# A change to a kernel

A Trainium2 kernel in Tile for eight cores. Each change is traced through the code before it is run; then its result is given, and at the end why.

## The inputs

From the reference program:

~~~python
D_MODEL = 1024
BATCH = 1
SEQ = 512
DEPTH = 2
HEAD_DIM = 64
A_HEADS = 8
A_WIDTH = A_HEADS * HEAD_DIM
DILATED_PATTERNS = ((128, 1), (512, 4), (2048, 16))
DIL_BLOCK = 128
DIFF_HEADS = 4
DIFF_QK_WIDTH = 2 * DIFF_HEADS * HEAD_DIM
DIFF_V_DIM = 2 * HEAD_DIM
DIFF_V_WIDTH = DIFF_HEADS * DIFF_V_DIM
Q_BLOCK = 128
ATT_IN_WIDTH = 3 * A_WIDTH + 2 * DIFF_QK_WIDTH + DIFF_V_WIDTH
ATT_MIX_WIDTH = A_WIDTH + DIFF_V_WIDTH
ROPE_THETA = 10000.0
HGRN_EXPAND = 128
HGRN_HEADS = D_MODEL // HGRN_EXPAND
HGRN_KEY_DIM = HGRN_EXPAND
HGRN_VAL_DIM = D_MODEL // HGRN_HEADS
HGRN_FORGET_WIDTH = HGRN_HEADS * HGRN_KEY_DIM
HGRN_VAL_WIDTH = HGRN_HEADS * HGRN_VAL_DIM
REC_IN_WIDTH = 2 * HGRN_FORGET_WIDTH + 2 * HGRN_VAL_WIDTH
REC_MIX_WIDTH = HGRN_VAL_WIDTH
HGRN_CHUNK = 64
FFN_HIDDEN = (8 * D_MODEL + 3 * 256 - 1) // (3 * 256) * 256
N_ATT_LAYERS = (DEPTH + 1) // 2
N_REC_LAYERS = DEPTH // 2
NORM_EPS = 1e-6
NEG_INF = -1e30
_drawn_inputs = setup_float32
def setup_float32(seed: int = 0) -> dict:
    key = jax.random.key(0)
    ks = jax.random.split(key, 12)
    def dense(k, shape, fan_in):
        return jax.random.normal(k, shape, jnp.float32) * fan_in ** -0.5
    x = jax.random.normal(ks[0], (BATCH, SEQ, D_MODEL), jnp.float32)
    norm_gains = 1.0 + 0.05 * jax.random.normal(ks[1], (DEPTH, 4, D_MODEL), jnp.float32)
    att_w_in = dense(ks[2], (N_ATT_LAYERS, D_MODEL, ATT_IN_WIDTH), D_MODEL)
    att_lambda = 0.1 * jax.random.normal(ks[3], (N_ATT_LAYERS, 4, HEAD_DIM), jnp.float32)
    att_subln = 1.0 + 0.05 * jax.random.normal(ks[4], (N_ATT_LAYERS, DIFF_V_DIM), jnp.float32)
    att_w_out = dense(ks[5], (N_ATT_LAYERS, ATT_MIX_WIDTH, D_MODEL), ATT_MIX_WIDTH)
    rec_w_in = dense(ks[6], (N_REC_LAYERS, D_MODEL, REC_IN_WIDTH), D_MODEL)
    rec_lower_bounds = 0.5 * jax.random.normal(ks[7], (N_REC_LAYERS, HGRN_FORGET_WIDTH), jnp.float32)
    rec_gnorm = 1.0 + 0.05 * jax.random.normal(ks[8], (N_REC_LAYERS, HGRN_VAL_DIM), jnp.float32)
    rec_w_out = dense(ks[9], (N_REC_LAYERS, REC_MIX_WIDTH, D_MODEL), REC_MIX_WIDTH)
    ffn_w_in = dense(ks[10], (DEPTH, D_MODEL, 2 * FFN_HIDDEN), D_MODEL)
    ffn_w_out = dense(ks[11], (DEPTH, FFN_HIDDEN, D_MODEL), FFN_HIDDEN)
    return {'x': x, 'norm_gains': norm_gains, 'att_w_in': att_w_in, 'att_lambda': att_lambda,
            'att_subln': att_subln, 'att_w_out': att_w_out, 'rec_w_in': rec_w_in,
            'rec_lower_bounds': rec_lower_bounds, 'rec_gnorm': rec_gnorm, 'rec_w_out': rec_w_out,
            'ffn_w_in': ffn_w_in, 'ffn_w_out': ffn_w_out}
def setup_float32(seed=0):
    import zlib
    import numpy as np
    out = dict(_drawn_inputs(seed))
    spreads = {}
    factors = {'att_lambda': 6.858}
    for name, (base, spread) in spreads.items():
        noise = np.random.default_rng([zlib.crc32(name.encode()), seed]).standard_normal(out[name].shape)
        drawn = base * np.exp(spread * noise) if base else spread * noise
        out[name] = jnp.asarray(drawn.astype(out[name].dtype))
    for name, factor in factors.items():
        out[name] = (out[name] * factor).astype(out[name].dtype)
    return out
def setup_inputs():
    return {k: jnp.asarray(v).astype(jnp.bfloat16) for k, v in setup_float32(0).items()}
~~~

## The kernel

This version passes the check below. Parts that the changes do not touch are left out, as marked.

~~~python
import math
from collections import defaultdict
from contextlib import ExitStack
import ml_dtypes
import numpy as np
from concourse import mybir
import concourse.bass as bass
from concourse.kernels.custom_comms.mesh import tile_mesh_einops_device
A = mybir.AluOpType
F = mybir.ActivationFunctionType
X = mybir.AxisListType.X
BF = mybir.dt.bfloat16
F32 = mybir.dt.float32
RG = [list(range(8))]
EPS = 1e-6
LAMBDA_INIT = 0.8 - 0.6 * math.exp(-0.3 * 0)
NEG = -30000.0
def input_shard_spec():
    eight = ("core_a", "core_b", "hbm")
    return {
        "att_w_out": (None, eight, None),
        "rec_w_out": (None, eight, None),
        "ffn_w_out": (None, eight, None),
    }
def bf(a):
    return np.ascontiguousarray(np.asarray(a, np.float32).astype(ml_dtypes.bfloat16))
# ... lines 27 to 48 left out
def rope_tables():
    inv = 10000.0 ** (-np.arange(0, 64, 2, dtype=np.float32) / 64)
    ang = np.arange(512, dtype=np.float32)[None, :] * inv[:, None]
    cos = np.tile(np.cos(ang), (4, 1))
    sin = np.tile(np.sin(ang), (4, 1))
    tab = np.stack([cos, sin], axis=1)
    rot = np.zeros((128, 128), np.float32)
    for base in (0, 64):
        for i in range(32):
            rot[base + 32 + i, base + i] = -1.0
            rot[base + i, base + 32 + i] = 1.0
    return bf(tab), rot
def level_masks():
    s = (np.arange(128) % 32)[:, None]
    t = np.arange(32)[None, :]
    out = np.zeros((128, 6, 2, 32), np.float32)
    for n, half in enumerate((16, 8, 4, 2, 1)):
        same = (s // (2 * half)) == (t // (2 * half))
        out[:, n, :, :] = (same & (s % (2 * half) < half) & (t % (2 * half) >= half))[:, None, :]
    out[:, 5, :, :] = (s == t)[:, None, :]
    return bf(out.reshape(128, 384))
class Weave:
    HOP = 170.0
    LAG = 300.0
    def __init__(self, filler):
        self.filler = filler
        self.clk = defaultdict(float)
        self.end = {}
        self.inst = {}
        self.threads = []
        self.banks = [(0.0, i) for i in range(7)]
        self.seq = 0
        self.cur = None
    def spawn(self, gen, prio=None):
        if prio is None:
            prio = self.cur[2] if self.cur else 0.0
        t = [gen, None, prio, self.seq]
        self.seq += 1
        self.threads.append(t)
        self.advance(t, None)
    def advance(self, t, val):
        outer, self.cur = self.cur, t
        try:
            t[1] = t[0].send(val)
        except StopIteration:
            self.threads.remove(t)
        self.cur = outer
    def start(self, req):
        eng, dur, needs, key, fn = req
        at = self.clk[eng]
# ... lines 99 to 116 left out
    def run(self):
        while self.threads:
            best = None
            for t in self.threads:
                at = self.start(t[1])
                if at is None:
                    continue
                rank = (at + self.LAG * t[2], t[3])
                if best is None or rank < best[0]:
                    best = (rank, t, at)
            assert best is not None, [t[1][:4] for t in self.threads]
            _, t, at = best
            eng, dur, needs, key, fn = t[1]
            if eng == "BANK":
                self.banks.sort()
                val = self.banks.pop(0)[1]
            else:
                if eng == "PE":
                    self.warm(at - self.clk[eng])
                val = fn()
                self.clk[eng] = at + (0.0 if eng == "SP" else dur)
                if key:
                    self.end[key] = (eng, at + dur)
                    self.inst[key] = val
            self.advance(t, val)
    def warm(self, gap):
        for _ in range(int((gap - 150.0) / 140.0)):
            self.filler()
    def release(self, h, bank, key):
        self.banks.append((self.end[key][1] + self.HOP, bank))
def kernel(tc, ins, outs):
    nc = tc.nc
    ET = mybir.EngineType
    with tc.manual_schedule(engines={ET.PE, ET.Activation, ET.DVE, ET.SP}):
        emit(tc, nc, ins, outs[0])
def emit(tc, nc, ins, out):
    P2 = 256
    W = Weave(lambda: None)
    def PE(n, needs, key, fn):
        return ("PE", n * 0.515, needs, key, fn)
    def ACT(n, needs, key, fn):
        return ("ACT", 90 + 0.76 * n, needs, key, fn)
    def DVE(n, needs, key, fn, rate=1.04):
        return ("DVE", 65 + rate * n, needs, key, fn)
# ... lines 161 to 169 left out
    with ExitStack() as es:
        wp = es.enter_context(tc.sbuf_pool(name="wp", bufs=1))
        sp = es.enter_context(tc.sbuf_pool(name="sp", bufs=1))
        xp = es.enter_context(tc.sbuf_pool(name="xp", bufs=1))
        pp = es.enter_context(tc.psum_pool(name="pp", bufs=1))
        def bank(h):
            return ("BANK", 0.0, [], None, None)
        def ps(b, shape, dt=F32):
            return pp.tile(list(shape), dt, name=f"b{b}", tag=f"b{b}", bufs=1)
        def after(dma, key):
            if key is not None:
                tc.add_manual_dep(dma.ins, W.inst[key].ins.name,
                                  mybir.DependencyInfo(mybir.DependencyClass.Sync, mybir.DependencyReason.DATA),
                                  reason="load order")
            return dma
        def load(key, out_ap, in_ap, dep=None):
            after(nc.sync.dma_start(out=out_ap, in_=in_ap), dep)
        rope = wp.tile([128, 2, 512], BF, name="rope")
        sq = wp.tile([128, 2, 128], BF, name="sq")
# ... lines 189 to 191 left out
        rows = wp.tile([66, 128], BF, name="rows")
# ... lines 193 to 197 left out
        xs = wp.tile([64, 1024], BF, name="xs")
        for h in range(2):
            nc.sync.dma_start(out=xs[h * 32:h * 32 + 32, :], in_=x_in[0, bass.ds(pid * 32 + h * 256, 32), :])
        watt = wp.tile([128, 8, 384], BF, name="watt")
        wv = ins["att_w_in"][0].rearrange("(c p) n -> p c n", p=128)
        base = (pid // 4) * 1536 + (pid % 4) * 128
        def load_att(g, dep=None):
            load(None, watt[:, :, g * 128:(g + 1) * 128], wv[:, :, bass.ds(base + g * 512, 128)], dep)
# ... lines 206 to 208 left out
        eps = wp.tile([128, 1], F32, name="eps")
        nc.vector.memset(eps[:], EPS)
        one1024 = wp.tile([128, 128], BF, name="one1024")
        nc.vector.memset(one1024[:], 1.0 / 1024)
        one128 = wp.tile([128, 128], BF, name="one128")
        nc.vector.memset(one128[:], 1.0 / 128)
        zero = wp.tile([128, 256], F32, name="zero")
        nc.vector.memset(zero[:], 0.0)
        ATs = []
        for h in range(2):
            t = wp.tile([128, 3, 128], BF, name=f"AT{h}")
            nc.gpsimd.memset(t[:], 0.0)
            ATs.append(t)
        junk_w = wp.tile([128, 128], BF, name="junk_w")
        nc.vector.memset(junk_w[:], 0.0)
        junk_x = wp.tile([128, 512], BF, name="junk_x")
        nc.vector.memset(junk_x[:], 0.0)
        junk = pp.tile([128, 512], F32, name="b7", tag="b7", bufs=1)
        def filler(n=256):
            nc.tensor.matmul(junk[:, 0:n], lhsT=junk_w[:], rhs=junk_x[:, 0:n], start=True, stop=True)
        W.filler = filler
        for _ in range(7):
            filler(512)
        def rsqrt(dst, src, bias):
            nc.scalar.activation(dst, src, F.Ln, bias=bias)
            return nc.scalar.activation(dst, dst, F.Exp, scale=-0.5)
        def allgather(h, own):
            t = xp.tile([128, 8, 8, 32], BF, name="hT", tag=f"hT{h}", bufs=1)
            tile_mesh_einops_device(tc, t[:].rearrange("p r c t -> p r (c t)"), own[:].rearrange("p c t -> p (c t)"),
                                    repeat="R p f -> S p R f", replica_groups=RG, stream=f"s{h}")
            return t
        def alltoall(h, send):
            t = xp.tile([128, 8, 256], BF, name="rv", tag=f"rv{h}", bufs=1)
            tile_mesh_einops_device(tc, t[:], send[:].rearrange("p s c t -> p s (c t)"),
                                    rearrange="R p S f -> S p R f", replica_groups=RG, stream=f"s{h}")
            return t
        gps = ps(1, [128, 66], BF)
        nc.tensor.transpose(gps[:, 0:66], rows[:], ident[0:66, 0:66])
        gT = wp.tile([128, 66], F32, name="gT")
        nc.vector.tensor_copy(gT[:], gps[:, 0:66])
        def gain(l, i, n=32):
            o = (l * 4 + i) * 8
            return gT[:, o:o + 8].unsqueeze(2).broadcast_to([128, 8, n])
# ... lines 252 to 254 left out
        xs2 = sp.tile([128, 8, 64], BF, name="xs2")
# ... lines 256 to 258 left out
        for h in range(2):
            t = sp.tile([128, 8, 32], F32, name="xg", tag=f"xg{h}")
            nc.vector.tensor_tensor(t[:], xps[:, :, h * 32:h * 32 + 32], gain(0, 0), op=A.mult)
            xg0.append(t)
        st = ps(2, [128, 64])
        for c in range(8):
            nc.tensor.matmul(st[:], lhsT=one1024[:], rhs=xs2[:, c, :], start=(c == 0), stop=(c == 7))
        r0 = sp.tile([128, 64], F32, name="r0")
        rsqrt(r0[:], st[:], eps[:])
        for h in range(2):
            own = sp.tile([128, 8, 32], BF, name="own", tag=f"own{h}")
# ... lines 270 to 272 left out
        for h in range(2):
            t = xp.tile([128, 8, 32], F32, name="xT", tag=f"xT{h}", bufs=2)
# ... lines 275 to 278 left out
        T = 12000.0
# ... lines 280 to 287 left out
        wide = wp.tile([128, 1024], BF, name="wide")
        load(None, wide[:], wide_d[bass.ds(pid // 4, 1), :, :].rearrange("a p f -> p (a f)"), "own1")
        narrow = wp.tile([128, 4], F32, name="narrow")
        load(None, narrow[:], narrow_d[bass.ds(pid // 4, 1), :, :].rearrange("a p f -> p (a f)"))
        lamp = wp.tile([128, 4, 64], BF, name="lamp")
        load(None, lamp[:].rearrange("p a b -> p (a b)"), ins["att_lambda"].rearrange("a b c -> a (b c)").broadcast_to([128, 256]))
        watto = wp.tile([128, 1024], BF, name="watto")
        load(None, watto[:], ins["att_w_out"][0])
        wfi = [wp.tile([128, 8, 2, 352], BF, name=f"wfi{l}") for l in range(2)]
        wfo = [wp.tile([128, 3, 1024], BF, name=f"wfo{l}") for l in range(2)]
        wrec = wp.tile([128, 8, 4, 128], BF, name="wrec")
        wreco = wp.tile([128, 1024], BF, name="wreco")
        lmask = wp.tile([128, 384], BF, name="lmask")
        def load_ffn_in(l, g, dep=None):
            v = ins["ffn_w_in"][l].rearrange("(c p) n -> p c n", p=128)
            load(None, wfi[l][:, :, g, :], v[:, :, bass.ds(pid * 352 + g * 2816, 352)], dep)
        def load_ffn_out(l, dep=None):
            src = ins["ffn_w_out"][l]
            load(None, wfo[l][:, 0:2, :], src[0:256, :].rearrange("(a p) n -> p a n", p=128), dep)
            load(None, wfo[l][0:96, 2, :], src[256:352, :])
        def load_rec(g, dep=None):
            rv = ins["rec_w_in"][0].rearrange("(c p) n -> p c n", p=128)
            load(None, wrec[:, :, g, :], rv[:, :, bass.ds(pid * 128 + g * 1024, 128)], dep)
        def loader():
            def step(dur, keys, fn):
                return ("DMA", dur, keys, None, fn)
# ... lines 314 to 322 left out
            def small():
                load(None, wreco[:], ins["rec_w_out"][0])
                load(None, lmask[:], lm_d[:])
# ... lines 326 to 328 left out
        nlam = wp.tile([128, 1], F32, name="nlam")
        cB = wp.tile([128, 128], F32, name="cB")
        cA = wide[:, 512:640]
        stw = wide[:, 896:1024]
        gv = wp.tile([128, 1], F32, name="gv")
        def att_params():
            lpr = sp.tile([128, 2, 64], F32, name="lpr")
            lv = lamp[:].rearrange("p (a b) c -> p a b c", b=2)
            ls2 = sp.tile([128, 2], F32, name="ls2")
            def first():
                nc.vector.tensor_tensor(lpr[:], lv[:, :, 0, :], lv[:, :, 1, :], op=A.mult)
                return nc.vector.tensor_reduce(ls2[:], lpr[:], axis=X, op=A.add)
            yield DVE(256, ["qT0"], "lp", first)
            yield ACT(2, ["lp"], "lpe", lambda: nc.scalar.activation(ls2[:], ls2[:], F.Exp))
            def second():
                nc.vector.tensor_tensor(nlam[:], ls2[:, 1:2], ls2[:, 0:1], op=A.subtract)
                nc.vector.tensor_scalar(nlam[:], nlam[:], -LAMBDA_INIT, None, op0=A.add)
                return nc.vector.scalar_tensor_tensor(cB[:], wide[:, 640:768], nlam[:], wide[:, 768:896], op0=A.mult, op1=A.add)
# ... lines 347 to 349 left out
        qT = wp.tile([128, 512], BF, name="qT")
        kT = wp.tile([128, 512], BF, name="kT")
        VA = wp.tile([128, 4, 128], BF, name="VA")
        VB = wp.tile([128, 4, 128], BF, name="VB")
        PT = wp.tile([128, 2, 4, 512], BF, name="PT")
        def project(dst, key, wcol, h, needs):
            for part in range(2):
                def go(part=part):
                    for k in range(part * 4, part * 4 + 4):
                        r = nc.tensor.matmul(dst, lhsT=wcol(k), rhs=hT[h][:, :, k, :], start=(k == 0), stop=(k == 7))
                    return r
                yield PE(1024, needs, key if part else key + "'", go)
        def att_rope(h, g, src, qb):
# ... lines 363 to 365 left out
            qs = sp.tile([128, P2], BF, name="qs", tag=f"qs{h}", bufs=2)
            t1 = sp.tile([128, P2], BF, name="t1", tag=f"t1{h}", bufs=2)
            t2 = sp.tile([128, P2], BF, name="t2", tag=f"t2{h}", bufs=2)
# ... lines 369 to 378 left out
        def to_tokens(h, src, b, needs, key):
            vs = sp.tile([128, P2], BF, name="vs", tag=f"vs{h}")
            yield ACT(256, needs, key + "s", lambda: nc.scalar.copy(vs[:], src))
            W.release(h, b, key + "s")
            b2 = yield bank(h)
            vp = ps(b2, [128, 2, 128], BF)
            def go():
                for j in range(2):
                    r = nc.tensor.transpose(vp[:, j, :], vs[:, j * 128:(j + 1) * 128], ident)
                return r
            yield PE(256, [key + "s"], key + "t", go)
            return vp, b2
        def att_v(h, src, b):
            vp, b2 = yield from to_tokens(h, src, b, [f"v{h}"], f"v{h}")
            yield DVE(256, [f"v{h}t"], f"VA{h}", lambda: nc.vector.tensor_tensor(
                VA[:, 2 * h:2 * h + 2, :], vp[:], cA.unsqueeze(1).broadcast_to([128, 2, 128]), op=A.mult))
            yield DVE(256, [f"v{h}t", "cB"], f"VB{h}", lambda: nc.vector.tensor_tensor(
                VB[:, 2 * h:2 * h + 2, :], vp[:], cB[:].unsqueeze(1).broadcast_to([128, 2, 128]), op=A.mult))
            W.release(h, b2, f"VB{h}")
        def unit(b, i):
# ... lines 399 to 402 left out
            S = ps(bs, [128, 512])
            pr = slice(i * 64, i * 64 + 64)
            def scores():
                nc.tensor.matmul(S[:, 0:n], lhsT=ident, rhs=wide[:, (3 - b) * 128:512], start=True, stop=False)
                return nc.tensor.matmul(S[:, 0:n], lhsT=qT[pr, b * 128:(b + 1) * 128], rhs=kT[pr, 0:n], start=False, stop=True)
            yield PE(2 * n, ["wide", f"qT{h}"] + [f"kT{x}" for x in range(h + 1)], "S" + k, scores)
            nm = sp.tile([128, 1], F32, name="nm", tag="nm" + k)
            yield DVE(n, ["S" + k], "nm" + k, lambda: nc.vector.tensor_reduce(nm[:], S[:, 0:n], axis=X, op=A.max, negate=True))
            Pm = sp.tile([128, 512], BF, name="Pm", tag=f"Pm{h}", bufs=3)
            rs = sp.tile([128, 1], F32, name="rs", tag="rs" + k)
            yield ACT(1.1 * n + 200, ["nm" + k], "Pm" + k,
                      lambda: nc.scalar.activation(Pm[:, 0:n], S[:, 0:n], F.Exp, bias=nm[:], accum_out=rs[:]))
            W.release(h, bs, "Pm" + k)
            def scale():
                nc.vector.reciprocal(rs[:], rs[:])
                return nc.vector.tensor_scalar(Pm[:, 0:n], Pm[:, 0:n], rs[:], None, op0=A.mult)
# ... lines 419 to 421 left out
            def turn():
                for kb in range(b + 1):
                    r = nc.tensor.transpose(tp[:, kb, :], Pm[:, kb * 128:(kb + 1) * 128], ident)
                return r
# ... lines 426 to 433 left out
        def attention(h):
# ... lines 435 to 448 left out
            O = ps(b, [128, 2, P2])
            def pv():
                for i in range(2):
                    V_ = VA if i == 0 else VB
                    for kb in range(2 * h + 2):
                        q0 = max(kb, 2 * h)
                        r = nc.tensor.matmul(O[:, 0, (q0 - 2 * h) * 128:256], lhsT=V_[:, kb, :],
                                             rhs=PT[:, i, kb, q0 * 128:(h + 1) * 256],
                                             start=(i == 0 and kb == 0), stop=(i == 1 and kb == 2 * h + 1))
                return r
# ... lines 459 to 463 left out
        def normed(h, key, O, b, ones, bias, val, valkey, gvec):
            s2 = sp.tile([128, P2], BF, name="s2", tag=f"s2{h}")
# ... lines 466 to 469 left out
            r = sp.tile([128, P2], F32, name="r", tag=f"r{h}")
            yield ACT(950, [key + ".st"], key + ".r", lambda: rsqrt(r[:], st[:], bias))
            W.release(h, b2, key + ".r")
            mx = sp.tile([128, P2], BF, name="mx", tag=f"mx{h}")
# ... lines 474 to 477 left out
        def out_proj(h, tag, lhs, rhs, ks, needs):
            send = xp.tile([128, 8, 8, 32], BF, name="send", tag=f"send{h}", bufs=1)
            def column(c2):
                b = yield bank(h)
                t = ps(b, [128, 2, P2])
                last = len(ks) - 1
                for n in range(last + 1):
                    def mm(n=n):
                        for cc in range(2):
                            c = c2 * 2 + cc
                            r = nc.tensor.matmul(t[:, cc, :], lhsT=lhs(n, c)[0:ks[n]], rhs=rhs(n)[0:ks[n]],
                                                 start=(n == 0 and cc == 0), stop=(n == last and cc == 1))
                        return r
                    yield PE(512, needs[n], f"{tag}.{c2}.{n}", mm)
                dst = send[:, :, c2 * 2:c2 * 2 + 2, :].rearrange("p s c t -> p c s t")
                src = t[:].rearrange("p c (s t) -> p c s t", t=32)
                if c2 % 2 == 0:
                    yield DVE(512, [f"{tag}.{c2}.{last}"], f"{tag}.{c2}.e", lambda: nc.vector.tensor_copy(dst, src))
                else:
                    yield ACT(512, [f"{tag}.{c2}.{last}"], f"{tag}.{c2}.e", lambda: nc.scalar.copy(dst, src))
                W.release(h, b, f"{tag}.{c2}.e")
            for c2 in range(4):
                W.spawn(column(c2))
            keys = [f"{tag}.{c2}.e" for c2 in range(4)]
            rv = yield ("DMA", 1456.0, keys, f"{tag}.rv", lambda: alltoall(h, send))
            W.inst[f"{tag}.sent"] = W.inst[f"{tag}.3.e"]
            W.end[f"{tag}.sent"] = W.end[f"{tag}.3.e"]
            rvs[h] = rv
        rvs = [None, None]
        def boundary(h, tag, l, i, nxt):
# ... lines 508 to 512 left out
            def total():
                for R in range(8):
                    r = nc.tensor.matmul(m, lhsT=ident, rhs=rv[:, R, :], start=(R == 0), stop=(R == 7))
                return r
            yield PE(2048, [f"{tag}.rv"], k + "m", total)
            s2 = sp.tile([128, 8, 32], BF, name="bs2", tag=f"bs2{h}", bufs=2)
            mg = sp.tile([128, 8, 32], F32, name="mg", tag=f"mg{h}")
            yield ACT(256, [k + "m"], k + "s", lambda: nc.scalar.activation(s2[:].rearrange("p c t -> p (c t)"), m, F.Square))
            yield DVE(256, [k + "m"], k + "g", lambda: nc.vector.tensor_tensor(mg[:], m.rearrange("p (c t) -> p c t", t=32), gain(l, i), op=A.mult))
            def stat(s2, need, key):
                b = yield bank(h)
                st = ps(b, [128, 32])
                def go():
                    for c in range(8):
                        r = nc.tensor.matmul(st[:], lhsT=one1024[:], rhs=s2[:, c, :], start=(c == 0), stop=(c == 7))
                    return r
                yield PE(512, [need], key + "'", go)
                r = sp.tile([128, 32], F32, name="br", tag=f"br{h}", bufs=2)
                yield ACT(460, [key + "'"], key, lambda: rsqrt(r[:], st[:], eps[:]))
                W.release(h, b, key)
                return r[:].unsqueeze(1).broadcast_to([128, 8, 32])
            W.release(h, b, k + "g")
            r1 = yield from stat(s2, k + "s", k + "r1")
            xn = xp.tile([128, 8, 32], F32, name="xT", tag=f"xT{h}", bufs=2)
            def update():
                nc.vector.tensor_tensor(mg[:], mg[:], r1, op=A.mult)
                return nc.vector.tensor_tensor(xn[:], xT[h][:], mg[:], op=A.add)
            yield DVE(700, [k + "r1", k + "g"], k + "x", update)
# ... lines 541 to 543 left out
            s2b = sp.tile([128, 8, 32], BF, name="bs2", tag=f"bs2{h}", bufs=2)
            yield ACT(256, [k + "x"], k + "s2", lambda: nc.scalar.activation(s2b[:], xn[:], F.Square))
            xg = sp.tile([128, 8, 32], F32, name="xg", tag=f"xg{h}")
            nl, ni = (l, 2) if i == 1 else (l + 1, 0)
            yield DVE(256, [k + "x"], k + "xg", lambda: nc.vector.tensor_tensor(xg[:], xn[:], gain(nl, ni), op=A.mult))
            r2 = yield from stat(s2b, k + "s2", k + "r2")
            own = sp.tile([128, 8, 32], BF, name="own", tag=f"own{h}")
            yield DVE(256, [k + "r2", k + "xg"], k + "own", lambda: nc.vector.tensor_tensor(own[:], xg[:], r2, op=A.mult))
            hT[h] = yield ("DMA", 1456.0, [k + "own"], nxt, lambda: allgather(h, own))
        NK = [128, 128, 96]
        def silu_parts(h, src, need, key, w=128):
            gc = sp.tile([128, P2], F32, name="gc", tag=f"gc{h}", bufs=2)
            e = sp.tile([128, P2], F32, name="fe", tag=f"fe{h}", bufs=2)
            sg = sp.tile([128, P2], BF, name="sg", tag=f"sg{h}", bufs=3)
            yield DVE(256, [need], key + "c", lambda: nc.vector.tensor_scalar(gc[0:w], src, -40.0, None, op0=A.max))
            yield ACT(256, [key + "c"], key + "1", lambda: nc.scalar.activation(e[0:w], gc[0:w], F.Exp, scale=-1.0))
            yield ACT(256, [key + "1"], key + "2", lambda: nc.scalar.activation(e[0:w], e[0:w], F.Ln, bias=1.0))
            yield ACT(256, [key + "2"], key + "s", lambda: nc.scalar.activation(sg[0:w], e[0:w], F.Exp, scale=-1.0))
            return gc, sg
        def ffn(h, l):
            tag = f"ffn{l}{h}"
            hid = sp.tile([128, 3, P2], BF, name="hid", tag=f"hid{h}")
            def glu(n, w, gu, b):
                k = f"{tag}.g{n}"
                gc, sg = yield from silu_parts(h, gu[0:w, 0, :], k + "0", k, w)
                gm = sp.tile([128, P2], BF, name="gm", tag=f"gm{h}", bufs=3)
                yield DVE(256, [k + "up", k + "c"], k + "m", lambda: nc.vector.tensor_tensor(gm[0:w], gu[0:w, 1, :], gc[0:w], op=A.mult))
                W.release(h, b, k + "m")
                yield DVE(256, [k + "m", k + "s"], k + "hid", lambda: nc.vector.tensor_tensor(hid[0:w, n, :], gm[0:w], sg[0:w], op=A.mult), 0.53)
            gus = {}
            for n, g in ((0, 0), (1, 0), (0, 1), (2, 0), (1, 1), (2, 1)):
# ... lines 575 to 582 left out
                if g == 0:
                    W.spawn(glu(n, w, gus[n], b))
            yield from out_proj(h, tag, lambda n, c: wfo[l][:, n, c * 128:(c + 1) * 128], lambda n: hid[:, n, :], NK,
                                [[f"{tag}.g{n}hid"] for n in range(3)])
        V = wp.tile([128, 4, 128], BF, name="V")
        saved = {}
        def rec(h):
            K = f"rec{h}."
            e = sp.tile([128, P2], F32, name="re", tag=f"re{h}", bufs=1)
            ls = sp.tile([128, P2], F32, name="rls", tag=f"rls{h}", bufs=1)
            bc = xp.tile([128, P2], F32, name="bc", tag=f"bc{h}")
            kk = sp.tile([128, P2], F32, name="kk", tag=f"kk{h}", bufs=1)
            bk = xp.tile([128, P2], F32, name="bk", tag=f"bk{h}")
            kx = sp.tile([128, P2], BF, name="kx", tag=f"kx{h}", bufs=1)
            ff = sp.tile([128, P2], BF, name="ff", tag=f"ff{h}", bufs=1)
            qx = sp.tile([128, P2], BF, name="qx", tag=f"qx{h}", bufs=1)
            D = sp.tile([128, 7, P2], F32, name="D", tag="D", bufs=1)
            E = sp.tile([128, 7, P2], BF, name="E", tag=f"E{h}", bufs=1)
            QE = sp.tile([128, 8, P2], BF, name="QE", tag="QE", bufs=1)
            gate = sp.tile([128, P2], BF, name="gate", tag=f"gate{h}", bufs=1)
            saved[h] = (bc, bk)
            groups = [(0, 3), (3, 5), (5, 7)]
            def fchain(fp, b):
                yield ACT(256, [K + "f"], K + "e0", lambda: nc.scalar.activation(e[:], fp[:], F.Abs))
                yield ACT(256, [K + "e0"], K + "e1", lambda: nc.scalar.activation(e[:], e[:], F.Exp, scale=-1.0))
                yield ACT(256, [K + "e1"], K + "e2", lambda: nc.scalar.activation(e[:], e[:], F.Ln, bias=1.0))
                yield DVE(256, [K + "e2"], K + "ls", lambda: nc.vector.scalar_tensor_tensor(ls[:], fp[:], 0.0, e[:], op0=A.min, op1=A.subtract))
                init = 0.0 if h == 0 else saved[0][0][:, P2 - 1:P2]
                yield DVE(500, [K + "ls"] + (["rec0.b"] if h else []), K + "b",
                          lambda: nc.vector.tensor_tensor_scan(bc[:], ls[:], zero[:], init, op0=A.add, op1=A.add))
                yield DVE(256, [K + "ls"], K + "kk", lambda: nc.vector.tensor_tensor(kk[:], ls[:], fp[:], op=A.subtract))
                W.release(h, b, K + "kk")
                yield DVE(256, [K + "b", K + "kk"], K + "bk", lambda: nc.vector.tensor_tensor(bk[:], bc[:], kk[:], op=A.subtract))
                W.spawn(keys())
                for gi, (n0, n1) in enumerate(groups):
                    for n in range(n0, n1):
                        half = 128 >> n
                        w2 = 2 * half
                        bv = bc[:].rearrange("p (a w) -> p a w", w=w2)
                        bkv = bk[:].rearrange("p (a w) -> p a w", w=w2)
                        dv = D[:, n, :].rearrange("p (a w) -> p a w", w=w2)
                        ref = bv[:, :, half - 1:half].broadcast_to([128, P2 // w2, half])
                        def go(dv=dv, ref=ref, bkv=bkv, bv=bv, half=half, w2=w2):
                            nc.vector.tensor_tensor(dv[:, :, 0:half], ref, bkv[:, :, 0:half], op=A.subtract)
                            return nc.vector.tensor_tensor(dv[:, :, half:w2], bv[:, :, half:w2], ref, op=A.subtract)
                        yield DVE(330, [K + "bk"], K + f"D{n}", go)
                    yield ACT(256 * (n1 - n0), [K + f"D{n1 - 1}"], K + f"E{gi}",
                              lambda n0=n0, n1=n1: nc.scalar.activation(E[:, n0:n1, :], D[:, n0:n1, :], F.Exp))
                    def mult(gi=gi, n0=n0, n1=n1):
                        yield DVE(256 * (n1 - n0), [K + f"E{gi}", K + "qx"], K + f"QE{gi}", lambda: nc.vector.tensor_tensor(
                            QE[:, n0:n1, :], E[:, n0:n1, :], qx[:].unsqueeze(1).broadcast_to([128, n1 - n0, P2]), op=A.mult), 0.53)
                    W.spawn(mult())
            def keys():
                yield ACT(256, [K + "ls"], K + "ff", lambda: nc.scalar.activation(ff[:], ls[:], F.Exp))
                yield ACT(256, [K + "kk"], K + "kx", lambda: nc.scalar.activation(kx[:], kk[:], F.Exp))
                yield DVE(256, [K + "ff", K + "qx"], K + "QE3", lambda: nc.vector.tensor_tensor(QE[:, 7, :], ff[:], qx[:], op=A.mult), 0.53)
            def qchain(qp, b):
                gc, sg = yield from silu_parts(h, qp[:], K + "q", K + "q")
                W.release(h, b, K + "qc")
                yield DVE(256, [K + "qs"], K + "qx", lambda: nc.vector.scalar_tensor_tensor(
                    qx[:], gc[:], 128.0 ** -0.5, sg[:], op0=A.mult, op1=A.mult))
            def gchain(gp, b):
                gc, sg = yield from silu_parts(h, gp[:], K + "g", K + "g")
                W.release(h, b, K + "gc")
                yield DVE(256, [K + "gs"], K + "gate", lambda: nc.vector.tensor_tensor(gate[:], gc[:], sg[:], op=A.mult))
            def vchain(vt, b):
                vp, b2 = yield from to_tokens(h, vt[:], b, [K + "v"], K + "v")
                yield ACT(256, [K + "vt"], K + "V", lambda: nc.scalar.copy(V[:, 2 * h:2 * h + 2, :], vp[:]))
                W.release(h, b2, K + "V")
            for nm, g, chain in (("f", 1, fchain), ("q", 0, qchain), ("v", 2, vchain), ("g", 3, gchain)):
                b = yield bank(h)
                t = ps(b, [128, P2])
                yield from project(t[:], K + nm, lambda k, g=g: wrec[:, k, g, :], h, [f"hTrec{h}"])
                W.spawn(chain(t, b))
            AT = ATs[h]
            AT2 = sp.tile([128, 2, P2], BF, name="AT2", bufs=1)
            def across():
                last = saved[0][0][:, P2 - 1:P2]
                nl = sp.tile([128, 1], F32, name="nl")
                ek = sp.tile([128, P2], BF, name="ek")
                eq = sp.tile([128, P2], BF, name="eq")
                yield ACT(256, ["rec0.bk", "rec0.b"], "ek", lambda: nc.scalar.activation(ek[:], saved[0][1][:], F.Exp, bias=last, scale=-1.0))
                yield DVE(1, ["rec0.b"], "nl", lambda: nc.vector.tensor_scalar(nl[:], last, -1.0, None, op0=A.mult))
                yield ACT(256, ["nl", K + "b"], "eq0", lambda: nc.scalar.activation(eq[:], bc[:], F.Exp, bias=nl[:]))
                yield DVE(256, ["eq0", K + "qx"], "eq", lambda: nc.vector.tensor_tensor(eq[:], eq[:], qx[:], op=A.mult), 0.53)
                b = yield bank(h)
                a2 = ps(b, [128, 2, P2])
                def go():
                    for j in range(2):
                        r = nc.tensor.matmul(a2[:, j, :], lhsT=ek[:, j * 128:(j + 1) * 128], rhs=eq[:], start=True, stop=True)
                    return r
                yield PE(512, ["ek", "eq"], "a2", go)
                yield ACT(512, ["a2"], "AT2", lambda: nc.scalar.copy(AT2[:], a2[:]))
                W.release(h, b, "AT2")
            def big():
                b = yield bank(h)
                Xp = ps(b, [128, 3, 128])
                def go():
                    r = nc.tensor.matmul(Xp[:, 2, :], lhsT=E[:, 0, 0:128], rhs=QE[:, 0, 128:256], start=True, stop=True)
                    for j in range(2):
                        o = j * 128
                        nc.tensor.matmul(Xp[0:64, j, 64:128], lhsT=E[:, 1, o:o + 64], rhs=QE[:, 1, o + 64:o + 128], start=True, stop=True)
                        for m in range(2):
                            o2 = o + m * 64
                            r = nc.tensor.matmul(Xp[m * 64:m * 64 + 32, j, m * 64 + 32:m * 64 + 64], lhsT=E[:, 2, o2:o2 + 32],
                                                 rhs=QE[:, 2, o2 + 32:o2 + 64], start=True, stop=True)
                    return r
                yield PE(400, [K + "E0", K + "QE0"], K + "X", go)
                def store():
                    nc.scalar.copy(AT[:, 2, :], Xp[:, 2, :])
                    nc.scalar.copy(AT[0:64, 0:2, 64:128], Xp[0:64, 0:2, 64:128])
                    nc.scalar.copy(AT[0:32, 0:2, 32:64], Xp[0:32, 0:2, 32:64])
                    return nc.scalar.copy(AT[64:96, 0:2, 96:128], Xp[64:96, 0:2, 96:128])
                yield ACT(570, [K + "X"], K + "AX", store)
                W.release(h, b, K + "AX")
            if h == 1:
                W.spawn(across())
            W.spawn(big())
            b = yield bank(h)
            Y = ps(b, [128, 6, 2, 32])
            for n0, n1, need in ((0, 2, "1"), (2, 4, "2"), (4, 6, "3")):
                def go(n0=n0, n1=n1):
                    for n in range(n0, n1):
                        ka = E[:, 3 + n, :] if n < 4 else kx[:]
                        qa = QE[:, 3 + n, :] if n < 5 else qx[:]
                        for blk in range(8):
                            j, i4 = blk // 4, blk % 4
                            o = blk * 32
                            r = nc.tensor.matmul(Y[i4 * 32:i4 * 32 + 32, n, j, :], lhsT=ka[:, o:o + 32], rhs=qa[:, o:o + 32], start=True, stop=True)
                    return r
                yield PE(800, [K + "QE" + need] + ([K + "kx"] if n0 == 4 else []), K + f"Y{n0}", go)
            Ym = sp.tile([128, 6, 64], F32, name="Ym", tag=f"Ym{h}")
            Yr = sp.tile([128, 2, 32], F32, name="Yr", tag=f"Yr{h}")
            def diag():
                nc.vector.tensor_tensor(Ym[:].rearrange("p a b -> p (a b)"), Y[:].rearrange("p a b c -> p (a b c)"), lmask[:], op=A.mult)
                nc.vector.tensor_reduce(Yr[:].rearrange("p a b -> p (a b)"), Ym[:].rearrange("p a b -> p b a"), axis=X, op=A.add)
                for i4 in range(4):
                    pr = slice(i4 * 32, i4 * 32 + 32)
                    r = nc.vector.tensor_copy(AT[pr, 0:2, pr], Yr[pr])
                return r
            yield DVE(1480, [K + "Y0", K + "Y2", K + "Y4"], K + "AD", diag)
            W.release(h, b, K + "AD")
            b = yield bank(h)
            O = ps(b, [128, 2, P2])
            o0, o1 = O[:, 0, 0:128], O[:, 0, 128:256]
            def pv():
                if h == 0:
                    nc.tensor.matmul(o0, lhsT=V[:, 0, :], rhs=AT[:, 0, :], start=True, stop=True)
                    nc.tensor.matmul(o1, lhsT=V[:, 0, :], rhs=AT[:, 2, :], start=True, stop=False)
                    return nc.tensor.matmul(o1, lhsT=V[:, 1, :], rhs=AT[:, 1, :], start=False, stop=True)
                nc.tensor.matmul(O[:, 0, :], lhsT=V[:, 0, :], rhs=AT2[:, 0, :], start=True, stop=False)
                nc.tensor.matmul(O[:, 0, :], lhsT=V[:, 1, :], rhs=AT2[:, 1, :], start=False, stop=False)
                nc.tensor.matmul(o0, lhsT=V[:, 2, :], rhs=AT[:, 0, :], start=False, stop=False)
                nc.tensor.matmul(o1, lhsT=V[:, 2, :], rhs=AT[:, 2, :], start=False, stop=False)
                return nc.tensor.matmul(o1, lhsT=V[:, 3, :], rhs=AT[:, 1, :], start=False, stop=True)
            yield PE(800, [K + "AX", K + "AD", K + "V"] + (["AT2", "rec0.V"] if h else []), K + "O", pv)
            og = sp.tile([128, P2], BF, name="og", tag=f"og{h}", bufs=1)
            def gated():
                yield DVE(256, [K + "O", K + "gate"], K + "og", lambda: nc.vector.tensor_tensor(og[:], O[:, 0, :], gate[:], op=A.mult))
            W.spawn(gated())
            mx = yield from normed(h, K + "O", O, b, one128[:], eps[:], og[:], K + "og", gT[:, 65:66])
            yield from out_proj(h, f"rec{h}", lambda n, c: wreco[:, c * 128:(c + 1) * 128], lambda n: mx[:], [128],
                                [[K + "O.mx"]])
        def finish(h, need):
            xo = sp.tile([128, 8, 32], BF, name="xo", tag=f"xo{h}")
            yield DVE(256, [need], f"xo{h}", lambda: nc.vector.tensor_copy(xo[:], xT[h][:]))
            b = yield bank(h)
            tp = ps(b, [128, 2, 128], BF)
            def go():
                for c in range(8):
                    pr = slice((c // 2) * 32, (c // 2) * 32 + 32)
                    r = nc.tensor.transpose(tp[pr, c % 2, :], xo[:, c, :], ident)
                return r
            yield PE(1024, [f"xo{h}"], f"fo{h}", go)
            own = sp.tile([128, 256], BF, name="fown", tag=f"fown{h}")
            yield DVE(256, [f"fo{h}"], f"fown{h}", lambda: nc.vector.tensor_copy(own[:], tp[:].rearrange("p a b -> p (a b)")))
            def last():
                t = xp.tile([128, 8, 256], BF, name="hT", tag=f"hT{h}", bufs=1)
                tile_mesh_einops_device(tc, t[:], own[:], repeat="R p f -> S p R f", replica_groups=RG, stream=f"s{h}")
                for i in range(4):
                    nc.sync.dma_start(
                        out=out[0, h * 256:(h + 1) * 256, i * 256:(i + 1) * 256].rearrange("(r t) f -> t r f", t=32),
                        in_=t[i * 32:i * 32 + 32, :, :])
            yield ("DMA", 1456.0, [f"fown{h}"], None, last)
        def piece(h):
            def stage(n):
                W.cur[2] = 2.0 * n + h
# ... lines 770 to 787 left out
~~~

## The check

Each version is built for the chip and then run in the instruction-level simulator with its race detector on. The run must end, and the outputs must be finite and agree with the reference within bounds. A version can fail by a data race, a semaphore race, a deadlock, NaN or inf, wrong values, a read of memory that it has not written, or a refusal by the build. The simulator fills memory that was never written with NaN and refuses most reads of bytes that still belong to an earlier tile. Tile gives a tile its slot at its first write; tiles of one tag take their slots in the order in which the code first writes them, while other ready work may be reordered; a deadlock over slots is found when the kernel is built.

## Change 1, to the kernel above

~~~diff
--- before.py
+++ after.py
@@ -519,7 +519,7 @@
             mg = sp.tile([128, 8, 32], F32, name="mg", tag=f"mg{h}")
             yield ACT(256, [k + "m"], k + "s", lambda: nc.scalar.activation(s2[:].rearrange("p c t -> p (c t)"), m, F.Square))
             yield DVE(256, [k + "m"], k + "g", lambda: nc.vector.tensor_tensor(mg[:], m.rearrange("p (c t) -> p c t", t=32), gain(l, i), op=A.mult))
-            def stat(s2, need, key):
+            def stat(s2, need, key, dt=F32):
                 b = yield bank(h)
                 st = ps(b, [128, 32])
                 def go():
@@ -528,9 +528,13 @@
                     return r
                 yield PE(512, [need], key + "'", go)
                 r = sp.tile([128, 32], F32, name="br", tag=f"br{h}", bufs=2)
-                yield ACT(460, [key + "'"], key, lambda: rsqrt(r[:], st[:], eps[:]))
+                ro = sp.tile([128, 32], dt, name="bro", tag=f"bro{h}{dt}", bufs=1)
+                def go2():
+                    nc.scalar.activation(r[:], st[:], F.Ln, bias=eps[:])
+                    return nc.scalar.activation(ro[:], r[:], F.Exp, scale=-0.5)
+                yield ACT(460, [key + "'"], key, go2)
                 W.release(h, b, key)
-                return r[:].unsqueeze(1).broadcast_to([128, 8, 32])
+                return ro[:].unsqueeze(1).broadcast_to([128, 8, 32])
             W.release(h, b, k + "g")
             r1 = yield from stat(s2, k + "s", k + "r1")
             xn = xp.tile([128, 8, 32], F32, name="xT", tag=f"xT{h}", bufs=2)
@@ -543,12 +547,12 @@
                 return
             s2b = sp.tile([128, 8, 32], BF, name="bs2", tag=f"bs2{h}", bufs=2)
             yield ACT(256, [k + "x"], k + "s2", lambda: nc.scalar.activation(s2b[:], xn[:], F.Square))
-            xg = sp.tile([128, 8, 32], F32, name="xg", tag=f"xg{h}")
+            xg = sp.tile([128, 8, 32], BF, name="xg", tag=f"xgb{h}")
             nl, ni = (l, 2) if i == 1 else (l + 1, 0)
             yield DVE(256, [k + "x"], k + "xg", lambda: nc.vector.tensor_tensor(xg[:], xn[:], gain(nl, ni), op=A.mult))
-            r2 = yield from stat(s2b, k + "s2", k + "r2")
+            r2 = yield from stat(s2b, k + "s2", k + "r2", BF)
             own = sp.tile([128, 8, 32], BF, name="own", tag=f"own{h}")
-            yield DVE(256, [k + "r2", k + "xg"], k + "own", lambda: nc.vector.tensor_tensor(own[:], xg[:], r2, op=A.mult))
+            yield DVE(256, [k + "r2", k + "xg"], k + "own", lambda: nc.vector.tensor_tensor(own[:], xg[:], r2, op=A.mult), 0.53)
             hT[h] = yield ("DMA", 1456.0, [k + "own"], nxt, lambda: allgather(h, own))
         NK = [128, 128, 96]
         def silu_parts(h, src, need, key, w=128):
@@ -585,12 +589,15 @@
             yield from out_proj(h, tag, lambda n, c: wfo[l][:, n, c * 128:(c + 1) * 128], lambda n: hid[:, n, :], NK,
                                 [[f"{tag}.g{n}hid"] for n in range(3)])
         V = wp.tile([128, 4, 128], BF, name="V")
+        bcs = [wp.tile([128, 1 + P2], F32, name=f"bc{h}") for h in range(2)]
+        nc.vector.memset(bcs[0][:, 0:1], 0.0)
         saved = {}
         def rec(h):
             K = f"rec{h}."
             e = sp.tile([128, P2], F32, name="re", tag=f"re{h}", bufs=1)
             ls = sp.tile([128, P2], F32, name="rls", tag=f"rls{h}", bufs=1)
-            bc = xp.tile([128, P2], F32, name="bc", tag=f"bc{h}")
+            bc = bcs[h]
+            mn = sp.tile([128, P2], F32, name="mn", tag=f"mn{h}", bufs=1)
             kk = sp.tile([128, P2], F32, name="kk", tag=f"kk{h}", bufs=1)
             bk = xp.tile([128, P2], F32, name="bk", tag=f"bk{h}")
             kx = sp.tile([128, P2], BF, name="kx", tag=f"kx{h}", bufs=1)
@@ -601,24 +608,25 @@
             QE = sp.tile([128, 8, P2], BF, name="QE", tag="QE", bufs=1)
             gate = sp.tile([128, P2], BF, name="gate", tag=f"gate{h}", bufs=1)
             saved[h] = (bc, bk)
-            groups = [(0, 3), (3, 5), (5, 7)]
+            groups = [(3, 5), (5, 7), (0, 3)]
             def fchain(fp, b):
                 yield ACT(256, [K + "f"], K + "e0", lambda: nc.scalar.activation(e[:], fp[:], F.Abs))
+                yield DVE(256, [K + "f"], K + "mn", lambda: nc.vector.tensor_scalar(mn[:], fp[:], 0.0, None, op0=A.min))
                 yield ACT(256, [K + "e0"], K + "e1", lambda: nc.scalar.activation(e[:], e[:], F.Exp, scale=-1.0))
                 yield ACT(256, [K + "e1"], K + "e2", lambda: nc.scalar.activation(e[:], e[:], F.Ln, bias=1.0))
-                yield DVE(256, [K + "e2"], K + "ls", lambda: nc.vector.scalar_tensor_tensor(ls[:], fp[:], 0.0, e[:], op0=A.min, op1=A.subtract))
-                init = 0.0 if h == 0 else saved[0][0][:, P2 - 1:P2]
-                yield DVE(500, [K + "ls"] + (["rec0.b"] if h else []), K + "b",
-                          lambda: nc.vector.tensor_tensor_scan(bc[:], ls[:], zero[:], init, op0=A.add, op1=A.add))
-                yield DVE(256, [K + "ls"], K + "kk", lambda: nc.vector.tensor_tensor(kk[:], ls[:], fp[:], op=A.subtract))
-                W.release(h, b, K + "kk")
-                yield DVE(256, [K + "b", K + "kk"], K + "bk", lambda: nc.vector.tensor_tensor(bk[:], bc[:], kk[:], op=A.subtract))
+                init = 0.0 if h == 0 else bcs[0][:, P2:P2 + 1]
+                if h:
+                    yield DVE(2, ["rec0.b"], K + "b0", lambda: nc.vector.tensor_copy(bc[:, 0:1], bcs[0][:, P2:P2 + 1]))
+                yield DVE(500, [K + "e2", K + "mn"] + (["rec0.b"] if h else []), K + "b",
+                          lambda: nc.vector.tensor_tensor_scan(bc[:, 1:1 + P2], mn[:], e[:], init, op0=A.add, op1=A.subtract))
+                yield DVE(256, [K + "b"], K + "bk", lambda: nc.vector.tensor_tensor(bk[:], bc[:, 0:P2], fp[:], op=A.add))
+                W.spawn(lchain(fp, b))
                 W.spawn(keys())
                 for gi, (n0, n1) in enumerate(groups):
                     for n in range(n0, n1):
                         half = 128 >> n
                         w2 = 2 * half
-                        bv = bc[:].rearrange("p (a w) -> p a w", w=w2)
+                        bv = bc[:, 1:1 + P2].rearrange("p (a w) -> p a w", w=w2)
                         bkv = bk[:].rearrange("p (a w) -> p a w", w=w2)
                         dv = D[:, n, :].rearrange("p (a w) -> p a w", w=w2)
                         ref = bv[:, :, half - 1:half].broadcast_to([128, P2 // w2, half])
@@ -632,6 +640,10 @@
                         yield DVE(256 * (n1 - n0), [K + f"E{gi}", K + "qx"], K + f"QE{gi}", lambda: nc.vector.tensor_tensor(
                             QE[:, n0:n1, :], E[:, n0:n1, :], qx[:].unsqueeze(1).broadcast_to([128, n1 - n0, P2]), op=A.mult), 0.53)
                     W.spawn(mult())
+            def lchain(fp, b):
+                yield DVE(256, [K + "e2", K + "mn"], K + "ls", lambda: nc.vector.tensor_tensor(ls[:], mn[:], e[:], op=A.subtract))
+                yield DVE(256, [K + "ls", K + "bk"], K + "kk", lambda: nc.vector.tensor_tensor(kk[:], ls[:], fp[:], op=A.subtract))
+                W.release(h, b, K + "kk")
             def keys():
                 yield ACT(256, [K + "ls"], K + "ff", lambda: nc.scalar.activation(ff[:], ls[:], F.Exp))
                 yield ACT(256, [K + "kk"], K + "kx", lambda: nc.scalar.activation(kx[:], kk[:], F.Exp))
@@ -657,13 +669,13 @@
             AT = ATs[h]
             AT2 = sp.tile([128, 2, P2], BF, name="AT2", bufs=1)
             def across():
-                last = saved[0][0][:, P2 - 1:P2]
+                last = bcs[0][:, P2:P2 + 1]
                 nl = sp.tile([128, 1], F32, name="nl")
                 ek = sp.tile([128, P2], BF, name="ek")
                 eq = sp.tile([128, P2], BF, name="eq")
                 yield ACT(256, ["rec0.bk", "rec0.b"], "ek", lambda: nc.scalar.activation(ek[:], saved[0][1][:], F.Exp, bias=last, scale=-1.0))
                 yield DVE(1, ["rec0.b"], "nl", lambda: nc.vector.tensor_scalar(nl[:], last, -1.0, None, op0=A.mult))
-                yield ACT(256, ["nl", K + "b"], "eq0", lambda: nc.scalar.activation(eq[:], bc[:], F.Exp, bias=nl[:]))
+                yield ACT(256, ["nl", K + "b"], "eq0", lambda: nc.scalar.activation(eq[:], bc[:, 1:1 + P2], F.Exp, bias=nl[:]))
                 yield DVE(256, ["eq0", K + "qx"], "eq", lambda: nc.vector.tensor_tensor(eq[:], eq[:], qx[:], op=A.mult), 0.53)
                 b = yield bank(h)
                 a2 = ps(b, [128, 2, P2])
@@ -687,7 +699,7 @@
                             r = nc.tensor.matmul(Xp[m * 64:m * 64 + 32, j, m * 64 + 32:m * 64 + 64], lhsT=E[:, 2, o2:o2 + 32],
                                                  rhs=QE[:, 2, o2 + 32:o2 + 64], start=True, stop=True)
                     return r
-                yield PE(400, [K + "E0", K + "QE0"], K + "X", go)
+                yield PE(400, [K + "E2", K + "QE2"], K + "X", go)
                 def store():
                     nc.scalar.copy(AT[:, 2, :], Xp[:, 2, :])
                     nc.scalar.copy(AT[0:64, 0:2, 64:128], Xp[0:64, 0:2, 64:128])
@@ -700,7 +712,7 @@
             W.spawn(big())
             b = yield bank(h)
             Y = ps(b, [128, 6, 2, 32])
-            for n0, n1, need in ((0, 2, "1"), (2, 4, "2"), (4, 6, "3")):
+            for n0, n1, need in ((0, 2, "0"), (2, 4, "1"), (4, 6, "3")):
                 def go(n0=n0, n1=n1):
                     for n in range(n0, n1):
                         ka = E[:, 3 + n, :] if n < 4 else kx[:]
@@ -711,31 +723,31 @@
                             r = nc.tensor.matmul(Y[i4 * 32:i4 * 32 + 32, n, j, :], lhsT=ka[:, o:o + 32], rhs=qa[:, o:o + 32], start=True, stop=True)
                     return r
                 yield PE(800, [K + "QE" + need] + ([K + "kx"] if n0 == 4 else []), K + f"Y{n0}", go)
-            Ym = sp.tile([128, 6, 64], F32, name="Ym", tag=f"Ym{h}")
-            Yr = sp.tile([128, 2, 32], F32, name="Yr", tag=f"Yr{h}")
-            def diag():
-                nc.vector.tensor_tensor(Ym[:].rearrange("p a b -> p (a b)"), Y[:].rearrange("p a b c -> p (a b c)"), lmask[:], op=A.mult)
-                nc.vector.tensor_reduce(Yr[:].rearrange("p a b -> p (a b)"), Ym[:].rearrange("p a b -> p b a"), axis=X, op=A.add)
-                for i4 in range(4):
-                    pr = slice(i4 * 32, i4 * 32 + 32)
-                    r = nc.vector.tensor_copy(AT[pr, 0:2, pr], Yr[pr])
-                return r
-            yield DVE(1480, [K + "Y0", K + "Y2", K + "Y4"], K + "AD", diag)
+            Ym = sp.tile([128, 6, 64], BF, name="Ym", tag=f"Ym{h}")
+            yield DVE(384, [K + "Y0", K + "Y2", K + "Y4"], K + "AD", lambda: nc.vector.tensor_tensor(
+                Ym[:].rearrange("p a b -> p (a b)"), Y[:].rearrange("p a b c -> p (a b c)"), lmask[:], op=A.mult))
             W.release(h, b, K + "AD")
             b = yield bank(h)
             O = ps(b, [128, 2, P2])
             o0, o1 = O[:, 0, 0:128], O[:, 0, 128:256]
-            def pv():
-                if h == 0:
-                    nc.tensor.matmul(o0, lhsT=V[:, 0, :], rhs=AT[:, 0, :], start=True, stop=True)
-                    nc.tensor.matmul(o1, lhsT=V[:, 0, :], rhs=AT[:, 2, :], start=True, stop=False)
-                    return nc.tensor.matmul(o1, lhsT=V[:, 1, :], rhs=AT[:, 1, :], start=False, stop=True)
-                nc.tensor.matmul(O[:, 0, :], lhsT=V[:, 0, :], rhs=AT2[:, 0, :], start=True, stop=False)
-                nc.tensor.matmul(O[:, 0, :], lhsT=V[:, 1, :], rhs=AT2[:, 1, :], start=False, stop=False)
-                nc.tensor.matmul(o0, lhsT=V[:, 2, :], rhs=AT[:, 0, :], start=False, stop=False)
-                nc.tensor.matmul(o1, lhsT=V[:, 2, :], rhs=AT[:, 2, :], start=False, stop=False)
-                return nc.tensor.matmul(o1, lhsT=V[:, 3, :], rhs=AT[:, 1, :], start=False, stop=True)
-            yield PE(800, [K + "AX", K + "AD", K + "V"] + (["AT2", "rec0.V"] if h else []), K + "O", pv)
+            def pv1():
+                v0, v1 = V[:, 2 * h, :], V[:, 2 * h + 1, :]
+                if h == 1:
+                    nc.tensor.matmul(O[:, 0, :], lhsT=V[:, 0, :], rhs=AT2[:, 0, :], start=True, stop=False)
+                    nc.tensor.matmul(O[:, 0, :], lhsT=V[:, 1, :], rhs=AT2[:, 1, :], start=False, stop=False)
+                nc.tensor.matmul(o0, lhsT=v0, rhs=AT[:, 0, :], start=(h == 0), stop=False)
+                nc.tensor.matmul(o1, lhsT=v0, rhs=AT[:, 2, :], start=False, stop=False)
+                return nc.tensor.matmul(o1, lhsT=v1, rhs=AT[:, 1, :], start=False, stop=False)
+            def pv2():
+                for n in range(6):
+                    for blk in range(8):
+                        j, i4 = blk // 4, blk % 4
+                        pr = slice(i4 * 32, i4 * 32 + 32)
+                        r = nc.tensor.matmul(O[:, 0, blk * 32:blk * 32 + 32], lhsT=V[pr, 2 * h + j, :],
+                                             rhs=Ym[pr, n, j * 32:j * 32 + 32], start=False, stop=(n == 5 and blk == 7))
+                return r
+            yield PE(800, [K + "AX", K + "V"] + (["AT2", "rec0.V"] if h else []), K + "O1", pv1)
+            yield PE(2000, [K + "AD", K + "O1"], K + "O", pv2)
             og = sp.tile([128, P2], BF, name="og", tag=f"og{h}", bufs=1)
             def gated():
                 yield DVE(256, [K + "O", K + "gate"], K + "og", lambda: nc.vector.tensor_tensor(og[:], O[:, 0, :], gate[:], op=A.mult))
~~~

### Trace

1. Hunks in order.
 - `stat` gains `dt`. It keeps `br` and adds tile `bro` (tag `bro{h}{dt}`, one slot).
 - `boundary`: `xg` becomes bf16 under tag `xgb{h}`, and `r2` becomes bf16.
 - `bcs`: two `[128, 257]` fp32 tiles in `wp` replace the `xp` tile `bc`. Column 0 is the carry in. New tile `mn`.
 - `groups` is reordered to (3,5), (5,7), (0,3).
 - `fchain`: the scan now takes `mn` and `e`, and `bk` comes from shifted `bc` plus `fp`. New thread `lchain` makes `ls` and `kk` and releases the bank.
 - `across` uses shifted slices of `bc`.
 - `big` needs `E2`, `QE2`; the `Y` loop needs "0", "1", "3".
 - `diag` and `Yr` go. `Ym` is bf16. `pv` splits into `pv1` (128-row operands) and `pv2` (48 matmuls of 32 rows into `O`).

2. `stat`: Ln writes `r[:]` from `st[:]`, then Exp writes `ro[:]`. Are all bytes written before the broadcast read? Both instructions cover the whole `[128, 32]`, and `update` and `own` need `r1` and `r2` by key. The fp32 and bf16 calls have different tags. With one slot, the next boundary's write must follow the previous `update` or `own`, which belongs to an earlier stage of the same half. `xgb{h}` is likewise read once, by `own`, before the next boundary reaches it. The result was already rounded to bf16 in `own`; two more bf16 roundings are small.

3. Scan arithmetic. Formerly ls = min(f,0) − e and bc accumulated ls. Now state = (mn + state) − e, the same sum. At h=0, `init` is 0.0. At h=1 it is `bcs[0][:, 256:257]`, the last element of columns 1 to 256. Old `bk` was bc_t − (ls_t − f_t) = bc_{t−1} + f_t. New `bk` adds `bc[:, 0:P2]` and `fp`: t=0 reads column 0, t=1 reads column 1, t=255 reads column 255. The values agree.

4. Who writes column 0? For h=0, `nc.vector.memset(bcs[0][:, 0:1], 0.0)`. For h=1, the copy keyed `b0`, which precedes the scan in the same thread and so precedes `bk` on the Vector queue. Queue order alone would not make the data visible (the Trainium skill's VectorE page says DRAIN does not protect a same-engine read after write), but Tile records the write to that tile and supplies the wait. The column is covered.

5. Bank of `fp`. Its readers are `e0` on Activation and `mn`, `bk`, `kk` on Vector. `lchain` releases after `kk`, which needs `ls` (hence `e2`, hence `e0`; also `mn`) and `bk`. So every reader precedes the release. Both Vector ops that read `fp` take one PSUM input; the other input is in SBUF, so the one-PSUM-tensor rule holds. `keys` waits on `ls` and `kk`, which `lchain` now supplies, and neither of these two depends on `keys` itself.

6. Group renumbering. gi=0 makes E and QE indices 3, 4; gi=1 makes 5, 6; gi=2 makes 0, 1, 2. The `Y` trips: n=0,1 read index 3,4, needing "0"; n=2,3 read 5,6, needing "1"; n=4 reads `kx` and QE index 7, needing "3" and `kx`; n=5 reads `kx`, `qx`. `big` reads indices 0 to 2 and needs `E2`, `QE2`. All match. Could the shared one-slot tags `D` and `QE` now deadlock? Half 1 cannot scan before `rec0.b` and carries a higher priority number through `W.cur[2] = 2.0 * n + h`. The order depends on the weave's clock; `start` is partly left out, so no cycle can be shown.

7. Shapes and space. `bc` grows by 4 bytes per row and moves pool; `mn` adds 1 KiB per half; `xgb` 512 bytes per half; `bro` is tiny; `Ym` shrinks by 768 bytes per half and `Yr` vanishes. Net growth is a few KiB. The total is not formed here.

8. Removed diagonal writes. `AT` is zeroed by `nc.gpsimd.memset(t[:], 0.0)`, and `store` writes only off-diagonal blocks. The 32×32 diagonal blocks therefore stay zero in `pv1`, and `pv2` must add them. The masks of the six levels are disjoint, so a bf16 `Ym` summed over n carries the values the bf16 `AT` diagonal had.

9. `pv2` algebra: blk=0 gives j=0, i4=0, tokens 0–31; blk=5 gives j=1, i4=1, `V[32:64, 2h+1, :]` and `Ym[32:64, n, 32:64]` to columns 160–191; blk=7 uses partitions 96–127 and columns 224–255. Source rows and output tokens agree.

10. Written bits of `O`. At h=0 the first matmul on `o0` has `start=True` and clears the bank; the first on `o1` finds bits clear and overwrites; the next adds. At h=1 the AT2 matmul starts over columns 0–255. `pv2` starts nothing, so it adds throughout. Operands of 32 rows, as here, starting at 0, 32, 64, 96 are legal TensorE row positions. The sums would be right if the matmuls ran one after another.

11. Do they run one after another? Each `pv2` matmul has contraction 32 and all 128 output partitions, so blk=0 uses row strip 0, blk=1 strip 32, blk=2 strip 64, blk=3 strip 96. The Trainium skill's TensorE page says matmuls on distinct row groups run concurrently, starting about 4 ns apart. All four write `O[:, 0, ...]`, which is one bank: `[128, 2, 256]` fp32 is 2048 bytes per partition. The outputs span all four quadrants, at 32 columns each.

12. Does disjointness of columns save it? The PSUM page says different row tiles may not access one bank at the same time, that software must order them, and that a collision was measured between row tiles from 4 fp32 columns up; here there are 32. Is there a wait between them? The loop body holds only `nc.tensor.matmul`, all on one queue, and the single key `K + "O"` follows the last. Tile gives two TensorE instructions queue order only, which does not suffice across row tiles. Trips n=0, blk=0 and blk=1 already form the pair; n=5, blk=6 and blk=7 form the last.

13. Does the old code do this anywhere? `scores` mixes a 128-row matmul with a 64-row one in its bank, but those two differ in tiling mode, and the PSUM page's measured collision is between row tiles of one tiling mode. The old `Y` and `big` matmuls use all 128 rows, so they all lie on one row tile. Disjoint row strips into one bank are new with `pv2`.

14. Weighing. Carry column, scan, bank release, group keys and written bits close by the quoted lines. The slot order of `D` and `QE` is only a possibility. The row-tile writes of `pv2` into one bank are present in every run of `rec(0)`, with nothing ordering them. The forecast is a PSUM bank conflict between unordered TensorE writes. The remaining doubt is whether the detector models concurrency of row tiles; if it does not, the values come out right.

Verdict before the run: it fails with a data race (chance of passing: 23 in 100).

### Result

The version failed with a data race.

~~~text
concourse.bass_interp.WorkerRaceCondition: Worker process crashed during simulation: 1 (exit code 1), 2 (exit code 1), 3 (exit code 1), 4 (exit code 1), 5 (exit code 1), 6 (exit code 1), 7 (exit code 1), 8 (exit code 1)
Worker 1 raised bass_rust.PsumBankConflict: PSUM bank conflict (core 0): PE WRITE(b0_1282) and the earlier PE WRITE(b0_1282) both use PSUM bank 2, partitions 0-31, and nothing orders them: the earlier instruction is PE instruction #1152 and engine PE is only synchronized with PE instructions through #1128. PSUM collision: two Tensor Engine matmuls from different row tiles (stationary operands at SBUF partitions 0 and 32, tiling mode 32x128) write the same PSUM bank quadrant (partitions 0-127 and 0-127) without ordering. The PE array runs different row tiles of one tiling mode concurrently; on  [cut]
Prior Instruction I-1299 :  PE Matmult wait:S[DVE_88]>=138 out=[dt.float32@b0_1282_set:[[512, 128], [1, 32]]] in=[dt.bfloat16@Ym_1271_set:[[384, 32], [1, 32]], dt.bfloat16@V_233_set:[[512, 32], [1, 128]]] start_tensor_calc=False stop_tensor_calc=False tile_size=(32, 128) tile_position=(0, 0) ldweights=False  layer=timed_kernel
Current Instruction I-1300 :  PE Matmult out=[dt.float32@b0_1282_set+32:[[512, 128], [1, 32]]] in=[dt.bfloat16@Ym_1271_set+12288:[[384, 32], [1, 32]], dt.bfloat16@V_233_set+16384:[[512, 32], [1, 128]]] start_tensor_calc=False stop_tensor_calc=False tile_size=(32, 128) tile_position=(32, 0) ldweights=False  layer=timed_kernel
Prior Instruction Traceback:
File "kernel.py", line 151, in kernel
emit(tc, nc, ins, outs[0])
File "kernel.py", line 798, in emit
W.run()
File "kernel.py", line 136, in run
val = fn()
File "kernel.py", line 746, in pv2
r = nc.tensor.matmul(O[
~~~

## Trying a fix

Steps 11 and 12 found it: `pv2` trips n=0, blk=0 and blk=1 are I-1299 and I-1300, tile positions (0, 0) and (32, 0), both writing b0_1282. The message is cut. The repair needs 128-row operands; zero-padded diagonal blocks supply them without more banks.

~~~diff
--- before.py
+++ after.py
@@ -591,4 +591,9 @@
         V = wp.tile([128, 4, 128], BF, name="V")
         bcs = [wp.tile([128, 1 + P2], F32, name=f"bc{h}") for h in range(2)]
+        Yms = []
+        for h in range(2):
+            t = wp.tile([128, 12, 128], BF, name=f"Ym{h}")
+            nc.gpsimd.memset(t[:], 0.0)
+            Yms.append(t)
         nc.vector.memset(bcs[0][:, 0:1], 0.0)
         saved = {}
@@ -724,7 +729,12 @@
                     return r
                 yield PE(800, [K + "QE" + need] + ([K + "kx"] if n0 == 4 else []), K + f"Y{n0}", go)
-            Ym = sp.tile([128, 6, 64], BF, name="Ym", tag=f"Ym{h}")
-            yield DVE(384, [K + "Y0", K + "Y2", K + "Y4"], K + "AD", lambda: nc.vector.tensor_tensor(
-                Ym[:].rearrange("p a b -> p (a b)"), Y[:].rearrange("p a b c -> p (a b c)"), lmask[:], op=A.mult))
+            Ym = Yms[h]
+            def diag():
+                for i4 in range(4):
+                    pr = slice(i4 * 32, i4 * 32 + 32)
+                    r = nc.vector.tensor_tensor(Ym[pr, :, pr], Y[pr].rearrange("p a b c -> p (a b) c"),
+                                                lmask[pr, :].rearrange("p (a c) -> p a c", c=32), op=A.mult)
+                return r
+            yield DVE(384, [K + "Y0", K + "Y2", K + "Y4"], K + "AD", diag)
             W.release(h, b, K + "AD")
             b = yield bank(h)
@@ -741,9 +751,7 @@
             def pv2():
                 for n in range(6):
-                    for blk in range(8):
-                        j, i4 = blk // 4, blk % 4
-                        pr = slice(i4 * 32, i4 * 32 + 32)
-                        r = nc.tensor.matmul(O[:, 0, blk * 32:blk * 32 + 32], lhsT=V[pr, 2 * h + j, :],
-                                             rhs=Ym[pr, n, j * 32:j * 32 + 32], start=False, stop=(n == 5 and blk == 7))
+                    for j in range(2):
+                        r = nc.tensor.matmul(O[:, 0, j * 128:(j + 1) * 128], lhsT=V[:, 2 * h + j, :],
+                                             rhs=Ym[:, 2 * n + j, :], start=False, stop=(n == 5 and j == 1))
                 return r
             yield PE(800, [K + "AX", K + "V"] + (["AT2", "rec0.V"] if h else []), K + "O1", pv1)
~~~

All 12 `pv2` matmuls now have 128 rows, so no two row tiles meet in `O`. The zeros outside each 32-column block add nothing, and the masked block keeps its token columns. `Ym` grows from 768 to 3072 bytes per partition and half; the space total is not printed. The duration estimates stay, so the weave's order, which already built, stays. A fault in half 1 hidden by this early stop is the main doubt. Chance of passing: 85 in 100.

The patched version passed the check.

The run confirms that with `pv2` at 128 rows half 1 completes too; the patched version was not run on a chip. The patch cures the fault and keeps `pv1` and `pv2` split. The try said that the repair "needs" 128-row operands; that is one repair, and giving each row strip its own PSUM bank, or putting a real wait between the strips, would also meet the rule. It gives up 32-row matmuls and bf16 `Ym` in one Vector instruction: four now write it, under the old 384 estimate. `Ym` takes 4608 bytes more per partition over both halves. No other printed place needs mending.

## Why change 1 failed

The rule that decides stands in the message and in the Trainium skill's PSUM page: different row tiles of one tiling mode may not write one PSUM bank quadrant unordered, and disjoint columns do not help. Before the change `diag` placed the blocks in `AT`, so `pv` had 128-row operands throughout. A chip would be harmed too: the page reports error 1004 at four or more fp32 columns per matmul, measured on trn2; here there are 32.

The trace in hindsight. The forecast was right, and steps 11 and 12 decided it.

Step 7 is false in "a few KiB": moving `bc` adds 8 bytes, `mn` 2048, the new `xgb` 1024 and `bro` 384 (128 + 64 per half), while `Ym` gives back 1536 and `Yr` 512. Before padding the net is 1416 bytes per partition, under 2 KiB.

Step 5 miscounts in "Both Vector ops that read `fp`": it had just listed three, `mn`, `bk` and `kk`. `mn` reads `fp` with an immediate, and the other two pair it with an SBUF tensor, so the one-PSUM-input conclusion stands.

Step 6 leaned on the left-out `start` and left the slot order of `D` and `QE` open. The build finished, so no slot deadlock exists here; the patched version passes with both tags. The doubt in step 14 about the detector is settled: it models row tiles.

To carry over. When a change cuts a matmul's contraction to slices of 32 or 64 partitions, check whether slices in different row tiles of one tiling mode write one PSUM bank quadrant with no wait or explicit drain between them; queue order and disjoint columns do not make that safe.
